# A change to a kernel

A Trainium2 kernel in raw Bass. Each change is traced through the code before it is run; then its result is given, and at the end why.

## The inputs

From the reference program:

~~~python
D_MODEL = 1024
BATCH = 1
SEQ = 512
DEPTH = 1
D_A = D_MODEL
CONV_A_WIDTH = 3
D_R = (D_MODEL * 5) // 4
N_RG_BLOCKS = 10
RG_BLOCK = D_R // N_RG_BLOCKS
CONV_R_WIDTH = 4
RG_C = 8.0
SPLITS = (D_A, 2 * D_A, 3 * D_A, 3 * D_A + D_R, 3 * D_A + 2 * D_R, 3 * D_A + 2 * D_R + D_MODEL)
D_IN = 3 * D_A + 2 * D_R + 2 * D_MODEL
N_EXPERTS = 16
N_GROUPS = 4
EXPERTS_PER_GROUP = N_EXPERTS // N_GROUPS
TOP_K = 2
D_FF_EXPERT = D_MODEL // 2
DN_ALPHA = (2.0 * DEPTH) ** 0.25
DN_BETA = (8.0 * DEPTH) ** -0.25
LN_EPS = 1e-5
kernel_name = 'hybrid_conv_rglru_grouped_moe_deepnorm'
_drawn_inputs = setup_inputs
def setup_inputs(seed: int = 0) -> dict:
    key = jax.random.key(seed)
    ks = jax.random.split(key, 24)
    def nrm(k, shape, scale):
        return jax.random.normal(k, shape, jnp.float32) * scale
    u = jax.random.uniform(ks[10], (DEPTH, D_R), jnp.float32, minval=0.9, maxval=0.999)
    p = u ** (1.0 / RG_C)
    rg_lambda = jnp.log(p) - jnp.log1p(-p)
    return {
        'x': nrm(ks[0], (BATCH, SEQ, D_MODEL), 1.0),
        'w_in': nrm(ks[1], (DEPTH, D_MODEL, D_IN), D_MODEL ** -0.5),
        'conv_a_w': nrm(ks[2], (DEPTH, CONV_A_WIDTH, D_A), CONV_A_WIDTH ** -0.5),
        'w_branch_a': nrm(ks[3], (DEPTH, D_A, D_MODEL), DN_BETA * D_A ** -0.5),
        'conv_r_w': nrm(ks[4], (DEPTH, CONV_R_WIDTH, D_R), CONV_R_WIDTH ** -0.5),
        'conv_r_b': nrm(ks[5], (DEPTH, D_R), 0.01),
        'w_rg_a': nrm(ks[6], (DEPTH, N_RG_BLOCKS, RG_BLOCK, RG_BLOCK), RG_BLOCK ** -0.5),
        'b_rg_a': nrm(ks[7], (DEPTH, N_RG_BLOCKS, RG_BLOCK), 0.01),
        'w_rg_x': nrm(ks[8], (DEPTH, N_RG_BLOCKS, RG_BLOCK, RG_BLOCK), RG_BLOCK ** -0.5),
        'b_rg_x': nrm(ks[9], (DEPTH, N_RG_BLOCKS, RG_BLOCK), 0.01),
        'rg_lambda': rg_lambda,
        'w_branch_r': nrm(ks[11], (DEPTH, D_R, D_MODEL), DN_BETA * D_R ** -0.5),
        'w_out': nrm(ks[12], (DEPTH, D_MODEL, D_MODEL), DN_BETA * D_MODEL ** -0.5),
        'ln1_g': 1.0 + nrm(ks[13], (DEPTH, D_MODEL), 0.02),
        'ln1_b': nrm(ks[14], (DEPTH, D_MODEL), 0.02),
        'w_router': nrm(ks[15], (D_MODEL, N_EXPERTS), D_MODEL ** -0.5),
        'b_router': nrm(ks[16], (N_EXPERTS,), 0.01),
        'w_exp_gate': nrm(ks[17], (DEPTH, N_EXPERTS, D_MODEL, D_FF_EXPERT), D_MODEL ** -0.5),
        'w_exp_up': nrm(ks[18], (DEPTH, N_EXPERTS, D_MODEL, D_FF_EXPERT), D_MODEL ** -0.5),
        'w_exp_down': nrm(ks[19], (DEPTH, N_EXPERTS, D_FF_EXPERT, D_MODEL), DN_BETA * D_FF_EXPERT ** -0.5),
        'ln2_g': 1.0 + nrm(ks[20], (DEPTH, D_MODEL), 0.02),
        'ln2_b': nrm(ks[21], (DEPTH, D_MODEL), 0.02),
    }
def setup_inputs(seed=0):
    import zlib
    import numpy as np
    out = dict(_drawn_inputs(seed))
    spreads = {}
    factors = {'b_rg_a': 84.043, 'b_rg_x': 32.393, 'ln2_g': 25.722, 'ln2_b': 23.947, 'conv_r_b': 2.717}
    for name, (base, spread) in spreads.items():
        noise = np.random.default_rng([zlib.crc32(name.encode()), seed]).standard_normal(out[name].shape)
        drawn = base * np.exp(spread * noise) if base else spread * noise
        out[name] = __import__('jax').numpy.asarray(drawn.astype(out[name].dtype))
    for name, factor in factors.items():
        out[name] = (out[name] * factor).astype(out[name].dtype)
    return out
~~~

## The kernel

This version passes the check below. Parts that the changes do not touch are left out, as marked.

~~~python
from contextlib import ExitStack
import concourse.bass as bass
from concourse import mybir
P = 128
F32 = mybir.dt.float32
F32R = mybir.dt.float32r
BF16 = mybir.dt.bfloat16
I32 = mybir.dt.int32
U32 = mybir.dt.uint32
ACT = mybir.ActivationFunctionType
ALU = mybir.AluOpType
AX = mybir.AxisListType.X
# ... lines 13 to 19 left out
        self.eng, self.sem, self.n = eng, sem, 0
    def link(self, ins):
        ins.then_inc(self.sem, 1)
        self.n = self.n + 1
        self.eng.wait_ge(self.sem, self.n)
# ... lines 25 to 30 left out
def trunk_moe(nc, x, w_in, conv_a_w, w_branch_a, conv_r_w, conv_r_b, w_rg_a, b_rg_a, w_rg_x, b_rg_x,
              rg_lambda, w_branch_r, w_out, ln1_g, ln1_b, w_router, b_router,
              w_exp_gate, w_exp_up, w_exp_down, ln2_g, ln2_b, out):
    _, S, D = x.shape
    DR = conv_r_b.shape[1]
    NE, DF = w_exp_gate.shape[1], w_exp_gate.shape[3]
    GRP = 4
    NG = NE // GRP
    KD, KR, KF = D // P, DR // P, DF // P
    TT = S // P
    ALPHA = 2.0 ** 0.25
    BLOCKS = NE + (2 * S - 1) // (P + 1)
    TRASH = S
# ... lines 44 to 64 left out
    x1d = nc.dram_tensor("x1d", (S + P, D), F32, kind="Internal").ap()
    acc = nc.dram_tensor("acc", (S + P, D), F32, kind="Internal").ap()
    tab = nc.dram_tensor("tab", (BLOCKS * P, 2), I32, kind="Internal").ap()
    with ExitStack() as ctx:
        base = (nc.sbuf_base + 31) // 32 * 32
        def at(name, kib, shape, dt=F32):
            return nc.alloc_sbuf_tensor_at(name, shape, dt, offset=base + int(kib * KIB))
        def sem(name):
            return ctx.enter_context(nc.semaphore(name))
# ... lines 74 to 102 left out
        x1 = at("x1", 186, [P, TT, D])
        ident = at("ident", 202, [P, P])
        before = at("before", 202.5, [P, P])
# ... lines 106 to 110 left out
        iota_e = at("iota_e", 204.9375, [P, NE])
        stat = at("stat", 206, [P, 48])
        dest = at("dest", 205.1875, [P, 2, TT], U32)
        ones_b = at("ones_b", 205.5, [P, P], BF16)
        before_b = at("before_b", 205.75, [P, P], BF16)
# ... lines 116 to 122 stand in the diff
        keys = at("keys", 205.34375, [P, 2, TT])
        tokid = at("tokid", 205.375, [P, TT, 2], BF16)
        r16 = [at(f"r16_{i}", 154 + 0.25 * i, [P, TT, NE]) for i in range(20)]
# ... lines 126 to 133 stand in the diff
        ln1_gb = at("ln1_gb", 96, [P, 2, D])
# ... lines 135 to 148 stand in the diff
        pairs = [ctx.enter_context(nc.psum_tensor(f"ps{n}", [P, 2, S], F32)) for n in "CDAB"]
        psC = pairs[0:2]
        psA, psB = ([pair[:, i, :] for i in range(2)] for pair in pairs[2:4])
        ps6 = [psC[0][:, 0, :], psC[0][:, 1, :], psC[1][:, 0, :], psC[1][:, 1, :], psB[0], psB[1]]
        back_ps = [pairs[2], pairs[2], pairs[0], pairs[1]]
# ... lines 154 to 157 left out
        masks = sem("masks")
        pool_step = sem("pool_step")
# ... lines 160 to 169 left out
        tile_done = sem("tile_done")
# ... lines 171 to 213 left out
        lmax_done = sem("lmax_done")
        exp_done = sem("exp_done")
        sel_done = sem("sel_done")
        pos_done = sem("pos_done")
        dest_done = sem("dest_done")
        plan_done = sem("plan_done")
        trash_zeroed = sem("trash_zeroed")
        tab_cleared = sem("tab_cleared")
        x1_stored = sem("x1_stored")
        acc_seeded = sem("acc_seeded")
# ... lines 224 to 226 left out
        pick_done = sem("pick_done")
# ... lines 228 to 231 left out
        e_landed = [sem(f"e_landed{s}") for s in range(6)]
        gu_hi = sem("gu_hi")
        gu_lo = sem("gu_lo")
        gu_used = sem("gu_used")
# ... lines 236 to 242 stand in the diff
        silu_done = sem("silu_done")
        h_done = sem("h_done")
        h_t = sem("h_t")
        h_h = sem("h_h")
        h_l = sem("h_l")
        y_evac = sem("y_evac")
        y_stored = sem("y_stored")
# ... lines 250 to 254 left out
        C_CR = lambda k, j: 3 * KD + k * KR + j
# ... lines 256 to 259 left out
        def load_expert(sp, b, s, expert=None, again=False):
# ... lines 261 to 276 left out
        def _(sp):
# ... lines 278 to 328 left out
            for n in range(HALVES * KD):
# ... lines 330 to 339 left out
                if n == 6:
                    for q, v in enumerate((ln1_g, ln1_b)):
                        sp.dma_start(ln1_gb[:, q, :], v.to_broadcast([P, D])).then_inc(ln1_landed, 16)
                if n in (7, 9, 11):
                    load_expert(sp, 0, (n - 1) // 2)
            for s in range(2):
                load_expert(sp, 1, s)
# ... lines 347 to 357 stand in the diff
            with sp.Fori(3, NE) as b:
                for s in range(4):
                    load_expert(sp, b, s, again=True)
# ... lines 361 to 365 left out
            more = sp.value_load(plan[0:1, 7:8], min_val=0, max_val=BLOCKS - NE)
            with sp.If(more > 0):
                with sp.Fori(0, more) as i:
# ... lines 369 to 371 left out
            for n, v in enumerate((ln2_g, ln2_b)):
                sp.dma_start(ln2_gb[:, n, :], v.to_broadcast([P, D])).then_inc(ln2_landed, 16)
            sp.wait_ge(y_stored, (more + NE) * 16)
            for t in range(TT):
                sp.dma_start(xa[:, t, :], acc[t * P:(t + 1) * P, :]).then_inc(got[t], 16)
# ... lines 377 to 381 left out
        def _(pool):
            nc.gpsimd.memset(ones[:], 1.0).then_inc(pool_step, 1)
            nc.gpsimd.memset(zero[:], 0.0).then_inc(pool_step, 1)
            nc.gpsimd.iota(iota_e[:], pattern=[[1, NE]], base=0, channel_multiplier=0,
                           allow_small_or_imprecise_dtypes=True).then_inc(pool_step, 1)
            nc.gpsimd.iota(slots[:], pattern=[[1, P]], base=0, channel_multiplier=0,
                           allow_small_or_imprecise_dtypes=True).then_inc(pool_step, 1)
            pool.wait_ge(pool_step, 4)
            nc.gpsimd.affine_select(out=ident[:], in_=ones[:], compare_op=ALU.is_equal, fill=0.0,
                                    base=0, pattern=[[-1, P]], channel_multiplier=1).then_inc(masks, 1)
            nc.gpsimd.affine_select(out=before[:], in_=ones[:], compare_op=ALU.is_gt, fill=0.0,
                                    base=0, pattern=[[1, P]], channel_multiplier=-1).then_inc(masks, 1)
            pool.wait_ge(masks, 2)
            nc.gpsimd.tensor_copy(before_b[:], before[:]).then_inc(masks, 1)
            nc.gpsimd.tensor_copy(ones_b[:], ones[:]).then_inc(masks, 1)
            for n in range(2):
                nc.gpsimd.iota(pick[:, n, :, 0], pattern=[[P, TT]], base=0,
                               channel_multiplier=1).then_inc(masks, 1)
            nc.gpsimd.iota(tokid[:, :, 0], pattern=[[0, TT]], base=0, channel_multiplier=1,
# ... lines 401 to 449 stand in the diff
                with pool.Fori(0, more) as i:
                    pool.wait_ge(y_stored, (i + NE) * 16)
                    pool.wait_ge(xe_t, i + NE)
# ... lines 453 to 460 stand in the diff
            for t in range(TT):
                pe.wait_ge(x_landed[t], 16)
                for k in range(KD):
                    mm = pe.transpose(pairs[t][:, k // 4, (k % 4) * P:(k % 4 + 1) * P],
                                      x1[:, t, k * P:(k + 1) * P], ident[:])
# ... lines 466 to 468 left out
            pe.transpose(psB[0][:, 0:NROW], rows[0:NROW, :], ident[0:NROW, 0:NROW]).then_inc(chan_t, 1)
# ... lines 470 to 478 left out
            def tile(N, p, bank, moving, K=KD, ready=None):
                pe.wait_ge(w_lo, N + 1)
                product(bank, (whi[p], wlo[p]), moving, K, ready).then_inc(tile_done, 1)
# ... lines 482 to 553 left out
            def warm(n, bank=psB[1]):
                for _ in range(n):
                    pe.matmul(bank, ehi[0][:, 0, 0:P], ehi[0][:, 0, :], start=True, stop=True)
# ... lines 557 to 580 left out
            warm(5)
            router(0)
            warm(3)
            x1_back(1)
            warm(5)
            router(1)
            warm(12)
            x1_back(2)
            warm(3)
            x1_back(3)
# ... lines 591 to 597 stand in the diff
                for q in range(t):
                    pe.matmul(psB[1][:, t * NE:(t + 1) * NE], ones_b[:], sel[:, q, :],
                              start=(q == 0), stop=False)
                pe.matmul(psB[1][:, t * NE:(t + 1) * NE], before_b[:], sel[:, t, :], start=(t == 0), stop=True)
            for q in range(TT):
# ... lines 603 to 615 stand in the diff
                for s in range(4):
                    if s % 2 == 0 and not first:
                        pe.wait_ge((silu_done, h_done)[s // 2], b)
# ... lines 619 to 633 left out
            def down(b, first=False):
                pe.wait_ge(h_l, b + 1)
                for s in range(2):
                    if not first:
                        pe.wait_ge(y_evac, b * 2 + (s - 1))
                    pe.wait_ge(d_lo, b * 2 + (s + 1))
                    for k in range(KF):
                        pe.matmul(psB[s], hT_hi[:, k, :], ehi[4 + s][:, k, :], start=(k == 0), stop=False)
                        pe.matmul(psB[s], hT_hi[:, k, :], elo[4 + s][:, k, :], start=False, stop=False)
                        mm = pe.matmul(psB[s], hT_lo[:, k, :], ehi[4 + s][:, k, :], start=False,
                                       stop=(k == KF - 1))
                    mm.then_inc(d_used, 1)
            warm(4, psB[0])
            for e in range(2):
                pe.wait_ge(by_done, e + 1)
                for t in range(TT):
# ... lines 650 to 670 stand in the diff
            down(NE - 1)
            pe.wait_ge(plan_done, 2)
# ... lines 673 to 679 stand in the diff
        @block.scalar
        def _(act):
            A = nc.scalar.activation
            def hi(N, p, K=KD, first=False):
                n, half = N
                act.wait_ge(w_landed[p], half * 16 + 16)
                if not first:
                    act.wait_ge(tile_done, n - 1)
                A(whi[p][:, 0:K, :], wst[p][:, 0:K, :], ACT.Copy).then_inc(w_hi, 1)
            for t in range(TT):
                act.wait_ge(xt_t, t + 1)
                A(xT_hi[:, :, t * P:(t + 1) * P], pairs[t][:].rearrange("p a (b c) -> p (a b) c", c=P),
                  ACT.Copy).then_inc(xt_hi, 1)
# ... lines 693 to 696 left out
            A(decay[:, 1, :], chan[:, C_LAM:C_LAM + KR], ACT.Abs).then_inc(decay_act, 1)
            act.wait_ge(decay_act, 1)
            A(decay[:, 2, :], decay[:, 1, :], ACT.Exp, scale=-1.0).then_inc(decay_act, 1)
            def conv_start(j, p, first=False):
                act.wait_ge(tile_done, j + 1)
# ... lines 702 to 705 left out
            def rg_round(j, p, first=False):
# ... lines 707 to 710 left out
                A(rg_hi[p][:], rg_st[p][:], ACT.Copy).then_inc(rgw_hi, 1)
# ... lines 712 to 743 left out
            with act.Fori(0, KD // 2) as i:
                for q in range(2):
                    j, m = 2 * i + q, 3 * q
                    N = lambda n: (6 * i + (N_A + m + n), 3 * i + (N_A + m + n) // 2)
                    act.wait_ge(tile_done, 6 * i + (N_A + m + 1))
                    act.wait_ge(v_done, j)
                    A(tmp[0][:], ps6[m], ACT.Copy).then_inc(c_read, 1)
# ... lines 751 to 754 left out
                    A(tmp[2][:], tmp[1][:], ACT.Identity, bias=0.0, scale=_col(chan, C_CA(2, 0), j)).then_inc(t_start, 1)
                    if q == 0:
                        A(tf[:, ds(i * QC, QC)], zf[:, ds(i * QC, QC)], ACT.Tanh, scale=-0.5)
                        A(zf[:, ds(i * QC, QC)], zf[:, ds(i * QC, QC)], ACT.Exp).then_inc(a_done, 1)
# ... lines 759 to 764 stand in the diff
                    act.wait_ge(tile_done, 2 * i + (N_BA + p + 1))
                    A(_tile(ya, 2 * i + p), psA[p], ACT.Copy).then_inc(ya_done, 1)
                    hi((2 * i + (N_BA + p + 2), i + (N_BA + p + 2) // 2), p)
                    if p == 0:
                        act.wait_ge(a_done, i + 1)
                        A(tf[:, ds(i * QC, QC)], tf[:, ds(i * QC, QC)], ACT.Sqrt).then_inc(sq_done, 1)
            act.wait_ge(bt_done, 4)
            with act.Fori(0, KR // 2) as i:
                for p in range(2):
                    j = 2 * i + p
                    act.wait_ge(tile_done, 2 * i + (N_YR + p + 1))
                    act.wait_ge(hg_done, 2 * i)
                    A(yr[p][:], psB[p], ACT.Copy).then_inc(y_sq, 1)
                    hi((2 * i + (N_YR + p + 2), i + (N_YR + p + 2) // 2), p)
                    act.wait_ge(y_q, j + 1)
                    A(tmp[2][:], tmp[1][:], ACT.Sigmoid, scale=GELU_S * GELU_A).then_inc(y_sig, 1)
            def hg_round(j):
                act.wait_ge(hg_done, j + 1)
                A(_tile(hg_hi, j), _tile(ibuf, j), ACT.Copy).then_inc(hg_h, 1)
            act.wait_ge(hg_done, KR)
            with act.Fori(0, KD // 2) as i:
                for p in range(2):
                    act.wait_ge(tile_done, 2 * i + (N_GA + p + 1))
                    act.wait_ge(m_done, 2 * i + p)
                    A(tmp[6][:], psA[p], ACT.Sigmoid).then_inc(ga_read, 1)
# ... lines 790 to 793 left out
            def gr(i, last):
                for p in range(2):
                    act.wait_ge(tile_done, 2 * i + (N_GR + p + 1))
                    A(_tile(sgr, 2 * i + p), psB[p], ACT.Sigmoid).then_inc(gr_read, 1)
# ... lines 798 to 817 left out
            def e_round_part(s, part):
                act.wait_ge(e_landed[s], 16)
                h = slice(2 * part, 2 * part + 2)
                ins = A(ehi[s][:, h, :], est[s][:, h, :], ACT.Copy)
# ... lines 822 to 827 left out
            for n in range(HALVES * KD):
                N, h, j = N_O + n, n // KD, n % KD
                act.wait_ge(tile_done, N + 1)
                if N + 2 < N_END:
                    q = (n + 2) % 3
                    act.wait_ge(w_landed[q], ((N_O // 2 if q < 2 else 0) + (n + 2) // 3 + 1) * 16)
                    A(whi[n % 2][:, 0:KD, :], wst[q][:, 0:KD, :], ACT.Copy).then_inc(w_hi, 1)
                A(yT[:, j, h * SH:(h + 1) * SH], psB[n % 2][:, 0:SH], ACT.Copy).then_inc(yT_done, 1)
# ... lines 836 to 841 left out
            act.wait_ge(tile_done, N_END)
# ... lines 843 to 850 left out
            act.wait_ge(lmax_done, 1)
            A(r16[1][:], r16[0][:], ACT.Exp).then_inc(exp_done, 1)
            def rows_round(b, first=False):
                act.wait_ge(xe_t, b + 1)
                if not first:
                    act.wait_ge(gu_used, b * 4)
                A(xe_hi[:], psC[0][:].rearrange("p a (k c) -> p (a k) c", c=P), ACT.Copy).then_inc(xe_h, 1)
            def silu(b, first=False):
# ... lines 859 to 861 left out
                A(sg[:], psA[0], ACT.Silu).then_inc(silu_done, 1)
            def hidden_round(b, first=False):
                act.wait_ge(h_t, b + 1)
# ... lines 865 to 880 stand in the diff
                rows_round(b + 1)
                e_round(b + 1, 2)
                e_round(b + 1, 3)
# ... lines 884 to 894 stand in the diff
            y_out(NE - 2, 0)
            hidden_round(NE - 1)
            e_round(NE - 1, 5)
            y_out(NE - 2, 1)
            for s in range(2):
                y_out(NE - 1, s)
            act.wait_ge(plan_done, 2)
            more = act.value_load(plan[0:1, 7:8], min_val=0, max_val=BLOCKS - NE)
            with act.If(more > 0):
                with act.Fori(0, more) as i:
# ... lines 905 to 908 left out
                    silu(b)
                    for s in range(2):
                        e_round(b, 4 + s)
# ... lines 912 to 918 stand in the diff
        @block.vector
        def _(dve):
            V = nc.vector
            chain = Chain(dve, dve_step)
            def lo(N, p, K=KD):
                dve.wait_ge(w_hi, N + 1)
                V.tensor_tensor(wlo[p][:, 0:K, :], wst[p][:, 0:K, :], whi[p][:, 0:K, :],
                                ALU.subtract).then_inc(w_lo, 1)
            for t in range(TT):
                dve.wait_ge(xt_hi, t + 1)
                V.tensor_tensor(xT_lo[:, :, t * P:(t + 1) * P],
                                pairs[t][:].rearrange("p a (b c) -> p (a b) c", c=P),
                                xT_hi[:, :, t * P:(t + 1) * P], ALU.subtract).then_inc(xt_lo, 1)
# ... lines 932 to 934 left out
            V.tensor_copy(chan[:, 0:NROW], psB[0][:, 0:NROW]).then_inc(chan_ready, 1)
            lo(1, 1)
            dve.wait_ge(decay_act, 2)
            e, s1, s2, acc = (decay[:, n, :] for n in (2, 3, 4, 5))
# ... lines 939 to 951 left out
            def rg_rest(j, p):
                dve.wait_ge(rgw_hi, j + 1)
                V.tensor_tensor(rg_lo[p][:], rg_st[p][:], rg_hi[p][:], ALU.subtract).then_inc(rgw_lo, 1)
            def conv_rest(j, p):
                dve.wait_ge(xc_start, j + 1)
                for k in (2, 1, 0):
                    d = 3 - k
                    ins = V.scalar_tensor_tensor(xc[p][:, d:S], psA[p][:, 0:S - d], _col(chan, C_CR(k, 0), j),
# ... lines 960 to 1083 left out
            def e_rest_part(s, part):
                dve.wait_ge(gu_hi, s + 1)
                h = slice(2 * part, 2 * part + 2)
                ins = V.tensor_tensor(elo[s][:, h, :], est[s][:, h, :], ehi[s][:, h, :], ALU.subtract)
                if part == 1:
                    ins.then_inc(gu_lo, 1)
            def residual(t):
                dve.wait_ge(y_t, t + 1)
                for h in range(2):
                    ins = V.scalar_tensor_tensor(x1[:, t, h * S:(h + 1) * S], x1[:, t, h * S:(h + 1) * S],
# ... lines 1094 to 1098 left out
            def variance(u, n, count, eps=LN_EPS):
                dve.wait_ge(stats_done, count)
                for v in range(u, u + n):
                    ins = V.bn_aggr(stat[:, 24 + 2 * v:26 + 2 * v],
                                    stat[:, 12 * v:12 * v + 12].rearrange("p (a c) -> p a c", c=6))
                chain.link(ins)
                for v in range(u, u + n):
                    ins = V.tensor_scalar(stat[:, 28 + v:29 + v], stat[:, 25 + 2 * v:26 + 2 * v], eps, 0.25,
                                          ALU.add, ALU.mult)
                ins.then_inc(var_done, 1)
            def rstd(u, n, count):
                dve.wait_ge(std_done, count)
                chain.link(V.reciprocal(stat[:, 32 + u:32 + u + n], stat[:, 30 + u:30 + u + n]))
                for v in range(u, u + n):
                    ins = V.scalar_tensor_tensor(stat[:, 34 + v:35 + v], stat[:, 32 + v:33 + v],
# ... lines 1114 to 1117 left out
            def scale_rows(row, src, u, gb, done):
                chain.link(V.scalar_tensor_tensor(row, src, stat[:, 24 + 2 * u:25 + 2 * u], gb[:, 0, :],
                                                  ALU.subtract, ALU.mult))
                V.scalar_tensor_tensor(row, row, stat[:, 38 + u:39 + u], gb[:, 1, :],
                                       ALU.mult, ALU.add).then_inc(done, 1)
            for n in range(HALVES * KD):
                if N_O + n + 2 < N_END:
                    dve.wait_ge(w_hi, N_O + n + 3)
                    V.tensor_tensor(wlo[n % 2][:, 0:KD, :], wst[(n + 2) % 3][:, 0:KD, :],
                                    whi[n % 2][:, 0:KD, :], ALU.subtract).then_inc(w_lo, 1)
# ... lines 1128 to 1138 left out
            for u in range(2):
                scale_rows(x1[:, u, :], x1[:, u, :], u, ln1_gb, x1_done)
            for u in range(2):
                residual(2 + u)
                dve.wait_ge(res_done, 3 + u)
                moments(_halves(x1[:, 2 + u, :], S), u)
            variance(0, 2, 8)
            rstd(0, 2, 2)
            for u in range(2):
                scale_rows(x1[:, 2 + u, :], x1[:, 2 + u, :], u, ln1_gb, x1_done)
            dve.wait_ge(x1_done, TT)
            for s in (2, 3, 4):
# ... lines 1151 to 1206 stand in the diff
            chain.link(ins)
            dve.wait_ge(pos_done, 1)
            cnt, ext, inc, bb = (r16[n][:, 0, :] for n in (9, 10, 11, 12))
            pos, row = r16[13], r16[14]
            at_pos = psB[1][:, 0:TT * NE].rearrange("p (t e) -> p t e", e=NE)
            for e in range(2):
                V.tensor_tensor(keys[:, e, :], keys[:, e, :], at_pos[:, :, e], ALU.add).then_inc(key_done, 1)
            for e in range(2):
                dve.wait_ge(key_done, e + 1)
                for t in range(TT):
                    ins = V.tensor_scalar(chosen_by[:, e, t, :], slots[:], keys[:, e, t:t + 1], None, ALU.is_equal)
                ins.then_inc(by_done, 1)
            V.tensor_copy(pos[:], at_pos)
            chain.link(V.tensor_copy(cnt, psB[1][:, TT * NE:(TT + 1) * NE]))
            for e in range(2):
                dve.wait_ge(pick_t, e + 1)
                V.tensor_scalar(pick0[:, e:e + 1], psA[e][:, 0:1], psA[e][:, 1:2],
                                None, ALU.add).then_inc(pick_done, 1)
            chain.link(V.tensor_scalar(ext, cnt, float(P), None, ALU.is_gt))
            for n in range(2, TT):
                chain.link(V.scalar_tensor_tensor(ext, cnt, float(n * P), ext, ALU.is_gt, ALU.add))
            chain.link(V.tensor_tensor_scan(inc, ones[:, 0:NE], ext, 0.0, ALU.mult, ALU.add))
            tt(bb, inc, ext, ALU.subtract)
            tt(bb, bb, iota_e[:], ALU.subtract)
            V.tensor_scalar(row[:], pos[:], float(P), None, ALU.is_ge)
            chain.link(V.tensor_scalar(bb, bb, float(P), float((NE - 1) * P), ALU.mult, ALU.add))
# ... lines 1233 to 1246 stand in the diff
            chain.link(V.tensor_scalar(owner, owner, float(NE - 1), None, ALU.min))
            chain.link(V.tensor_copy(plan[:, 0:more_n], owner))
            V.tensor_copy(plan[:, 7:8], inc[:, NE - 1:NE]).then_inc(plan_done, 2)
            e_rest(0, 5)
            def rows_rest(b):
                dve.wait_ge(xe_h, b + 1)
                V.tensor_tensor(xe_lo[:], psC[0][:].rearrange("p a (k c) -> p (a k) c", c=P), xe_hi[:],
                                ALU.subtract).then_inc(xe_l, 1)
            def hidden(b, first=False):
# ... lines 1256 to 1259 left out
                V.tensor_tensor(hb[:], sg[:], psA[1], ALU.mult).then_inc(h_done, 1)
            def hidden_rest(b):
                dve.wait_ge(h_h, b + 1)
                V.tensor_tensor(hT_lo[:], psC[1][:, 0, :].rearrange("p (k c) -> p k c", c=P), hT_hi[:],
                                ALU.subtract).then_inc(h_l, 1)
            rows_rest(0)
            def turn(b, prev=True, first=False):
                e_rest(b + 1, 0)
                e_rest(b + 1, 1)
                hidden(b, first)
                rows_rest(b + 1)
                e_rest(b + 1, 2)
                e_rest(b + 1, 3)
                if prev:
                    e_rest(b, 4)
                    e_rest(b, 5)
                hidden_rest(b)
# ... lines 1277 to 1338 left out
~~~

## The check

Each version is built for the chip and then run in the instruction-level simulator with its race detector on. The run must end, and the outputs must be finite and agree with the reference within bounds. A version can fail by a data race, a semaphore race, a deadlock, NaN or inf, wrong values, a read of memory that it has not written, or a refusal by the build. The simulator fills memory that was never written with NaN and refuses most reads of bytes that still belong to an earlier tile.

## Change 1, to the kernel above

~~~diff
--- before.py
+++ after.py
@@ -116,7 +116,7 @@
         slots = at("slots", 206.25, [P, P], BF16)
         pick = at("pick", 206.5, [P, 2, TT, 2], I32)
         lists = at("lists", 206.625, [P, BLOCKS, 2], I32)
-        vacant = at("vacant", 207, [P, BLOCKS, 2], I32)
+        vacant = at("vacant", 102.5, [P, P, 2], I32)
         plan = at("plan", 205.25, [P, 8], I32)
         pick0 = at("pick0", 205.28125, [P, 2], U32)
         cur = at("cur", 205.3125, [P, 2], I32)
@@ -126,8 +126,8 @@
         r4 = [at(f"r4_{i}", 159.5 + 0.0625 * i, [P, TT, NG]) for i in range(8)]
         r1 = [at(f"r1_{i}", 160 + 0.015625 * 2 * i, [P, TT]) for i in range(16)]
         sel = at("sel", 161, [P, TT, NE], BF16)
-        r6 = at("r6", 161.25, [P, TT, NG, 6])
-        onehot = at("onehot", 155.25, [P, 2, TT, NE])
+        won_e = at("won_e", 162, [P, TT * NG, 12])
+        won_g = at("won_g", 161.25, [P, TT, 12])
         chosen = at("chosen", 155.75, [P, 2, TT, NE])
         rowsum = at("rowsum", 161.75, [P, 2, TT])
         x1T = at("x1T", 138, [P, TT, KD, P])
@@ -135,14 +135,14 @@
         est = [at(f"est{s}", 8 * s, [P, 4, DF]) for s in range(6)]
         ehi = [at(f"ehi{s}", o, [P, 4, DF], F32R) for s, o in enumerate([48, 56, 64, 72, 108, 170])]
         elo = [at(f"elo{s}", o, [P, 4, DF], F32R) for s, o in enumerate([80, 88, 96, 116, 124, 178])]
-        xe = at("xe", 138, [P, D])
+        xe = [at("xe0", 138, [P, D]), at("xe1", 132, [P, D])]
         xe_hi = at("xe_hi", 142, [P, KD, P], F32R)
         xe_lo = at("xe_lo", 146, [P, KD, P], F32R)
         sg = at("sg", 150, [P, DF])
         hb = at("hb", 152, [P, DF])
         hT_hi = at("hT_hi", 154, [P, KF, P], F32R)
         hT_lo = at("hT_lo", 156, [P, KF, P], F32R)
-        yb = at("yb", 158, [P, D])
+        yb = [at("yb0", 158, [P, D]), at("yb1", 104, [P, D])]
         ln2_gb = at("ln2_gb", 162, [P, 2, D])
         chosen_by = at("chosen_by", 152, [P, 2, TT, P], BF16)
         xa = at("xa", 0, [P, TT, D])
@@ -236,7 +236,8 @@
         d_hi = sem("d_hi")
         d_lo = sem("d_lo")
         d_used = sem("d_used")
-        xe_landed = sem("xe_landed")
+        xe_landed = [sem(f"xe_landed{p}") for p in range(2)]
+        more_landed = sem("more_landed")
         xe_t = sem("xe_t")
         xe_h = sem("xe_h")
         xe_l = sem("xe_l")
@@ -347,11 +348,9 @@
             for t in range(TT):
                 sp.wait_ge(x1_done, t + 1)
                 sp.dma_start(x1d[t * P:(t + 1) * P, :], x1[:, t, :]).then_inc(x1_stored, 16)
+            for t in range(TT):
+                sp.dma_start(acc[t * P:(t + 1) * P, :], x1[:, t, :]).then_inc(acc_seeded, 16)
             for s in range(2, 6):
-                if s == 5:
-                    sp.wait_ge(xe_landed, 16)
-                    for t in range(TT):
-                        sp.dma_start(acc[t * P:(t + 1) * P, :], x1[:, t, :]).then_inc(acc_seeded, 16)
                 load_expert(sp, 1, s)
             for s in range(4):
                 load_expert(sp, 2, s)
@@ -401,49 +400,50 @@
                            allow_small_or_imprecise_dtypes=True).then_inc(masks, 1)
             nc.gpsimd.iota(tokid[:, :, 1], pattern=[[P, TT]], base=0, channel_multiplier=0,
                            allow_small_or_imprecise_dtypes=True).then_inc(masks, 1)
-            nc.gpsimd.iota(vacant[:, :, 0], pattern=[[0, BLOCKS]], base=TRASH,
-                           channel_multiplier=1).then_inc(masks, 1)
+            nc.gpsimd.iota(vacant[:, :, 0], pattern=[[1, P]], base=TRASH,
+                           channel_multiplier=0).then_inc(masks, 1)
             nc.gpsimd.memset(vacant[:, :, 1], 0).then_inc(masks, 1)
             pool.wait_ge(masks, 10)
+            pool.wait_ge(tile_done, 20)
+            pool.dma_start(tab.rearrange("(b p) w -> b p w", p=P), vacant[0:BLOCKS]).then_inc(tab_cleared, 16)
             for dram in (acc, x1d):
                 pool.dma_start(dram[S:S + P, :], zero[:]).then_inc(trash_zeroed, 16)
-            pool.dma_start(tab.rearrange("(b p) w -> p b w", p=P), vacant[:]).then_inc(tab_cleared, 16)
             pool.wait_ge(tab_cleared, 16)
             pool.wait_ge(trash_zeroed, 32)
-            def gather(idx, most=S - 1):
-                pool.indirect_dma_start(out=xe[:], out_offset=None, in_=x1d,
+            def gather(b, idx, most=S - 1):
+                pool.indirect_dma_start(out=xe[b % 2][:], out_offset=None, in_=x1d,
                                         in_offset=bass.IndirectOffsetOnAxis(ap=idx, axis=0),
-                                        bounds_check=most, oob_is_err=False).then_inc(xe_landed, 16)
-            def scatter_add(idx, n_before):
-                pool.wait_ge(y_evac, n_before * 2 + 2)
-                if not (isinstance(n_before, int) and n_before == 0):
-                    pool.wait_ge(y_stored, n_before * 16)
+                                        bounds_check=most, oob_is_err=False).then_inc(xe_landed[b % 2], 16)
+            def scatter_add(b, idx):
+                pool.wait_ge(y_evac, b * 2 + 2)
+                if b > 0:
+                    pool.wait_ge(y_stored, b * 16)
                 pool.sem_inc(pool_step, 1)
                 pool.indirect_dma_start(out=acc, out_offset=bass.IndirectOffsetOnAxis(ap=idx, axis=0),
-                                        in_=yb[:], in_offset=None, compute_op=ALU.add).then_inc(y_stored, 16)
+                                        in_=yb[b % 2][:], in_offset=None, compute_op=ALU.add).then_inc(y_stored, 16)
             pool.wait_ge(x1_stored, 16 * TT)
             pool.wait_ge(pick_done, 1)
-            gather(pick0[:, 0:1])
-            pool.wait_ge(dest_done, 1)
+            gather(0, pick0[:, 0:1])
+            pool.wait_ge(pick_done, 2)
+            gather(1, pick0[:, 1:2])
+            pool.wait_ge(dest_done, 2)
             for n in range(2):
                 for t in range(TT):
                     pool.indirect_dma_start(
                         out=tab, out_offset=bass.IndirectOffsetOnAxis(ap=dest[:, n, t:t + 1], axis=0),
                         in_=pick[:, n, t, :], in_offset=None).then_inc(scat, 16)
-                if n == 0:
-                    pool.wait_ge(xe_t, 1)
-                    pool.wait_ge(pick_done, 2)
-                    gather(pick0[:, 1:2])
             pool.wait_ge(scat, 16 * 2 * TT)
             pool.dma_start(lists[:], tab.rearrange("(b p) w -> p b w", p=P)).then_inc(lists_landed, 16)
             pool.wait_ge(lists_landed, 16)
-            pool.wait_ge(acc_seeded, 16 * TT)
             for b in range(2, NE):
-                pool.wait_ge(xe_t, b)
-                gather(lists[:, b, 0:1].bitcast(U32))
-                scatter_add(lists[:, b - 2, 0:1].bitcast(U32), b - 2)
-            for b in range(NE - 2, NE):
-                scatter_add(lists[:, b, 0:1].bitcast(U32), b)
+                pool.wait_ge(xe_t, b - 1)
+                gather(b, lists[:, b, 0:1].bitcast(U32))
+                if b == 2:
+                    pool.wait_ge(acc_seeded, 16 * TT)
+                if b >= 4:
+                    scatter_add(b - 4, lists[:, b - 4, 0:1].bitcast(U32))
+            for b in range(NE - 4, NE):
+                scatter_add(b, lists[:, b, 0:1].bitcast(U32))
             pool.wait_ge(plan_done, 2)
             more = pool.value_load(plan[0:1, 7:8], min_val=0, max_val=BLOCKS - NE)
             with pool.If(more > 0):
@@ -453,8 +453,15 @@
                     pool.dma_start(cur[:], tab[ds(i * P + NE * P, P), :]).then_inc(cur_landed, 16)
                     pool.wait_ge(cur_landed, i * 16 + 16)
                     pool.sem_inc(pool_step, 1)
-                    gather(cur[:, 0:1].bitcast(U32), None)
-                    scatter_add(cur[:, 0:1].bitcast(U32), i + NE)
+                    pool.indirect_dma_start(out=xe[0][:], out_offset=None, in_=x1d,
+                                            in_offset=bass.IndirectOffsetOnAxis(ap=cur[:, 0:1].bitcast(U32), axis=0)
+                                            ).then_inc(more_landed, 16)
+                    pool.wait_ge(y_evac, i * 2 + (2 * NE + 2))
+                    pool.wait_ge(y_stored, (i + NE) * 16)
+                    pool.sem_inc(pool_step, 1)
+                    pool.indirect_dma_start(out=acc, out_offset=bass.IndirectOffsetOnAxis(ap=cur[:, 0:1].bitcast(U32),
+                                                                                          axis=0),
+                                            in_=yb[0][:], in_offset=None, compute_op=ALU.add).then_inc(y_stored, 16)
         @block.tensor
         def _(pe):
             pe.wait_ge(masks, 2)
@@ -591,7 +598,7 @@
             router(2)
             warm(2)
             router(3)
-            warm(30)
+            warm(9)
             pe.wait_ge(sel_done, 1)
             pe.wait_ge(masks, 8)
             for t in range(TT):
@@ -603,13 +610,13 @@
                 mm = pe.matmul(psB[1][:, TT * NE:(TT + 1) * NE], ones_b[:], sel[:, q, :],
                                start=(q == 0), stop=(q == TT - 1))
             mm.then_inc(pos_done, 1)
-            def rows_t(b):
-                pe.wait_ge(xe_landed, b * 16 + 16)
+            def rows_t(b, p, landed, count):
+                pe.wait_ge(landed, count)
                 if not (isinstance(b, int) and b == 0):
                     pe.wait_ge(xe_l, b)
                 for k in range(KD):
                     mm = pe.transpose(psC[0][:, k // 4, (k % 4) * P:(k % 4 + 1) * P],
-                                      xe[:, k * P:(k + 1) * P], ident[:])
+                                      xe[p][:, k * P:(k + 1) * P], ident[:])
                 mm.then_inc(xe_t, 1)
             def gate_up(b, first=False):
                 pe.wait_ge(xe_l, b + 1)
@@ -650,21 +657,25 @@
                     mm = pe.matmul(psA[e][:, 0:2], chosen_by[:, e, t, :], tokid[:, t, :],
                                    start=(t == 0), stop=(t == TT - 1))
                 mm.then_inc(pick_t, 1)
-            warm(24, psB[0])
-            rows_t(0)
+            warm(14, psB[0])
+            rows_t(0, 0, xe_landed[0], 16)
             warm(9, psB[0])
             gate_up(0, first=True)
-            rows_t(1)
+            rows_t(1, 1, xe_landed[1], 16)
             hidden_t(0, first=True)
             gate_up(1)
-            rows_t(2)
+            rows_t(2, 0, xe_landed[0], 32)
             down(0, first=True)
             hidden_t(1)
-            with pe.Fori(2, NE - 1) as b:
+            def turn(b, p, landed, count):
                 gate_up(b)
-                rows_t(b + 1)
+                rows_t(b + 1, p, landed, count)
                 down(b - 1)
                 hidden_t(b)
+            with pe.Fori(1, NE // 2 - 1) as i:
+                turn(2 * i, 1, xe_landed[1], i * 16 + 16)
+                turn(2 * i + 1, 0, xe_landed[0], i * 16 + 32)
+            turn(NE - 2, 1, xe_landed[1], NE // 2 * 16)
             gate_up(NE - 1)
             down(NE - 2)
             hidden_t(NE - 1)
@@ -673,7 +684,7 @@
             more = pe.value_load(plan[0:1, 7:8], min_val=0, max_val=BLOCKS - NE)
             with pe.If(more > 0):
                 with pe.Fori(0, more) as i:
-                    rows_t(i + NE)
+                    rows_t(i + NE, 0, more_landed, i * 16 + 16)
                     gate_up(i + NE)
                     hidden_t(i + NE)
                     down(i + NE)
@@ -759,6 +770,7 @@
                     hi(N(4), m % 2)
                     act.wait_ge(u_done, j + 1)
                     A(_tile(u_hi, j), tmp[3][:], ACT.Copy).then_inc(u_h, 1)
+            act.wait_ge(tab_cleared, 16)
             act.wait_ge(trash_zeroed, 32)
             with act.Fori(0, KD // 2) as i:
                 for p in range(2):
@@ -865,16 +877,16 @@
                 if not first:
                     act.wait_ge(d_used, b * 2)
                 A(hT_hi[:], psC[1][:, 0, :].rearrange("p (k c) -> p k c", c=P), ACT.Copy).then_inc(h_h, 1)
-            def y_out(b, s, first=False):
+            def y_out(b, s):
                 act.wait_ge(d_used, b * 2 + (s + 1))
-                if first:
+                if b < 2:
                     act.wait_ge(lists_landed, 16)
                 else:
-                    act.wait_ge(y_stored, b * 16)
-                A(yb[:, s * DF:(s + 1) * DF], psB[s], ACT.Copy,
+                    act.wait_ge(y_stored, b * 16 - 16)
+                A(yb[b % 2][:, s * DF:(s + 1) * DF], psB[s], ACT.Copy,
                   scale=lists[:, b, 1:2].bitcast(F32)).then_inc(y_evac, 1)
             rows_round(0, first=True)
-            def turn(b, prev=True, first=False, first_prev=False):
+            def turn(b, prev=True, first=False):
                 e_round(b + 1, 0)
                 e_round(b + 1, 1)
                 silu(b, first)
@@ -884,11 +896,10 @@
                 for s in range(2):
                     if prev:
                         e_round(b, 4 + s)
-                        y_out(b - 1, s, first_prev)
+                        y_out(b - 1, s)
                 hidden_round(b, first)
             turn(0, prev=False, first=True)
-            turn(1, first_prev=True)
-            for b in range(2, NE - 1):
+            for b in range(1, NE - 1):
                 turn(b)
             silu(NE - 1)
             e_round(NE - 1, 4)
@@ -912,7 +923,7 @@
                     hidden_round(b)
                     act.wait_ge(d_used, b * 2 + 2)
                     act.wait_ge(y_stored, b * 16)
-                    A(yb[:], pairs[3][:].rearrange("p a s -> p (a s)"), ACT.Copy,
+                    A(yb[0][:], pairs[3][:].rearrange("p a s -> p (a s)"), ACT.Copy,
                       scale=lists[:, ds(b, 1), 1].bitcast(F32)).then_inc(y_evac, 2)
             for t in range(TT):
                 _std(act, 2 + t, var_done, std_done, stat, t % 2, 1)
@@ -1151,56 +1162,39 @@
                 e_rest(0, s)
             dve.wait_ge(small_landed, 32)
             def b16(v):
-                return v[:].unsqueeze(2).to_broadcast([P, TT, NE])
+                return v.unsqueeze(2).to_broadcast([P, TT, NE])
             def tt(o, a, b, op):
                 chain.link(V.tensor_tensor(o, a, b, op))
             def red(o, a, op):
                 chain.link(V.tensor_reduce(o, a, AX, op))
             ex, iota3 = r16[1], iota_e[:].unsqueeze(1).to_broadcast([P, TT, NE])
+            lb, inside = r16[2], r16[4]
+            def beats(o, v):
+                o = o[:].rearrange("p g (a b) -> p g a b", b=4)
+                for d, mine, other in ((1, o[:, :, 0:3, 0], o[:, :, 0:3, 3]),
+                                       (2, o[:, :, 0:2, 1], o[:, :, 1:3, 2]),
+                                       (3, o[:, :, 0:1, 2], o[:, :, 2:3, 1])):
+                    V.tensor_tensor(mine, v[:, :, 0:4 - d], v[:, :, d:4], ALU.is_ge)
+                    ins = V.tensor_tensor(other, v[:, :, d:4], v[:, :, 0:4 - d], ALU.is_gt)
+                chain.link(ins)
+            def fours(v):
+                return v[:].rearrange("p t (g e) -> p (t g) e", e=GRP)
             dve.wait_ge(logit_done, TT)
-            tt(r16[0][:], psB[0][:, 0:TT * NE].rearrange("p (t e) -> p t e", e=NE),
+            tt(lb[:], psB[0][:, 0:TT * NE].rearrange("p (t e) -> p t e", e=NE),
                brow[:].unsqueeze(1).to_broadcast([P, TT, NE]), ALU.add)
-            red(r1[0][:], r16[0][:], ALU.max)
-            V.tensor_tensor(r16[0][:], r16[0][:], b16(r1[0]), ALU.subtract).then_inc(lmax_done, 1)
+            red(r1[0][:], lb[:], ALU.max)
+            V.tensor_tensor(r16[0][:], lb[:], b16(r1[0][:]), ALU.subtract).then_inc(lmax_done, 1)
+            beats(won_e, fours(lb))
+            red(r16[3][:].rearrange("p t e -> p (t e)"), won_e[:].rearrange("p g (e c) -> p (g e) c", c=3), ALU.add)
+            chain.link(V.tensor_scalar(inside[:], r16[3][:], 1.5, None, ALU.is_ge))
             dve.wait_ge(exp_done, 1)
-            red(r1[1][:], ex[:], ALU.add)
-            chain.link(V.reciprocal(r1[2][:], r1[1][:]))
-            pr = r16[2]
-            tt(pr[:], ex[:], b16(r1[2]), ALU.mult)
-            g4 = pr[:].rearrange("p t (g e) -> p t g e", e=GRP)
-            score = r4[0]
-            V.tensor_tensor(r6[:, :, :, 0:3], g4[:, :, :, 0:3], g4[:, :, :, 1:4], ALU.add)
-            V.tensor_tensor(r6[:, :, :, 3:5], g4[:, :, :, 0:2], g4[:, :, :, 2:4], ALU.add)
-            tt(r6[:, :, :, 5:6], g4[:, :, :, 0:1], g4[:, :, :, 3:4], ALU.add)
-            red(score[:], r6[:], ALU.max)
-            def first_of(o, idx, vals, width, best, scratch):
-                bb = best[:].unsqueeze(2).to_broadcast([P, TT, width])
-                it = iota_e[:, 0:width].unsqueeze(1).to_broadcast([P, TT, width])
-                tt(scratch, vals, bb, ALU.is_lt)
-                chain.link(V.scalar_tensor_tensor(scratch, scratch, 99.0, it, ALU.mult, ALU.add))
-                red(idx[:], scratch, ALU.min)
-                tt(o, it, idx[:].unsqueeze(2).to_broadcast([P, TT, width]), ALU.is_equal)
-            red(r1[3][:], score[:], ALU.max)
-            first_of(r4[2][:], r1[4], score[:], NG, r1[3], r4[3][:])
-            pm, pw = r16[3], r16[4]
-            gm = r4[2][:].unsqueeze(3).to_broadcast([P, TT, NG, GRP])
-            V.tensor_scalar(r4[4][:], r4[2][:], -1.0, None, ALU.add)
-            tt(pw[:].rearrange("p t (g e) -> p t g e", e=GRP), g4, gm, ALU.mult)
-            tt(pm[:].rearrange("p t (g e) -> p t g e", e=GRP), pw[:].rearrange("p t (g e) -> p t g e", e=GRP),
-               r4[4][:].unsqueeze(3).to_broadcast([P, TT, NG, GRP]), ALU.add)
-            red(r1[5][:], pm[:], ALU.max)
-            oh1, oh2 = (onehot[:, n] for n in range(2))
-            first_of(oh1, r1[6], pm[:], NE, r1[5], chosen[:, 0])
-            chain.link(V.scalar_tensor_tensor(pm[:], oh1, -4.0, pm[:], ALU.mult, ALU.add))
-            red(r1[7][:], pm[:], ALU.max)
-            first_of(oh2, r1[8], pm[:], NE, r1[7], chosen[:, 0])
-            V.tensor_tensor(sel[:], oh1, oh2, ALU.add).then_inc(sel_done, 1)
-            tt(r1[9][:], r1[5][:], r1[7][:], ALU.add)
-            chain.link(V.reciprocal(r1[10][:], r1[9][:]))
-            dve.wait_ge(masks, 6)
-            for n in range(2):
-                chain.link(V.scalar_tensor_tensor(pick[:, n, :, 1].bitcast(F32), r1[5 + 2 * n][:], 1.0 / ALPHA, r1[10][:],
-                                                  ALU.mult, ALU.mult))
+            tt(r16[5][:], ex[:], inside[:], ALU.mult)
+            red(r4[0][:].rearrange("p t g -> p (t g)"), fours(r16[5]), ALU.add)
+            beats(won_g, r4[0])
+            red(r4[1][:].rearrange("p t g -> p (t g)"), won_g[:].rearrange("p t (g c) -> p (t g) c", c=3), ALU.add)
+            V.scalar_tensor_tensor(sel[:].rearrange("p t (g e) -> p (t g) e", e=GRP),
+                                   r4[1][:].rearrange("p t g -> p (t g)").unsqueeze(2).to_broadcast([P, TT * NG, GRP]),
+                                   2.5, fours(inside), ALU.is_ge, ALU.mult).then_inc(sel_done, 1)
             dve.wait_ge(sel_done, 1)
             for e in range(2):
                 ins = V.tensor_scalar(keys[:, e, :], sel[:, :, e], -1000.0, 1000.0, ALU.mult, ALU.add)
@@ -1233,14 +1227,27 @@
             tt(row[:], row[:], bb.unsqueeze(1).to_broadcast([P, TT, NE]), ALU.mult)
             tt(row[:], row[:], pos[:], ALU.add)
             chain.link(V.scalar_tensor_tensor(row[:], iota3, float(P), row[:], ALU.mult, ALU.add))
+            chain.link(V.scalar_tensor_tensor(row[:], row[:], 1.0, sel[:], ALU.add, ALU.mult))
+            V.tensor_reduce(rowsum[:, 0, :], row[:], AX, ALU.max)
+            red(r1[1][:], row[:], ALU.add)
+            chain.link(V.tensor_tensor(rowsum[:, 1, :], r1[1][:], rowsum[:, 0, :], ALU.subtract))
+            chain.link(V.tensor_scalar(dest[:], rowsum[:], -1.0, None, ALU.add))
+            paid = [r16[6], r16[7]]
+            tt(r16[8][:], ex[:], sel[:], ALU.mult)
+            tt(r16[3][:], row[:], b16(rowsum[:, 0, :]), ALU.is_equal)
+            tt(paid[0][:], r16[8][:], r16[3][:], ALU.mult)
+            tt(paid[1][:], r16[8][:], paid[0][:], ALU.subtract)
             for n in range(2):
-                ins = V.tensor_tensor(chosen[:, n], onehot[:, n], row[:], ALU.mult)
-            chain.link(ins)
-            red(rowsum[:], chosen[:], ALU.add)
-            V.tensor_copy(dest[:], rowsum[:]).then_inc(dest_done, 1)
+                V.tensor_reduce(r1[5 + n][:], paid[n][:], AX, ALU.add)
+            red(r1[7][:], r16[8][:], ALU.add)
+            chain.link(V.reciprocal(r1[8][:], r1[7][:]))
+            dve.wait_ge(masks, 6)
+            for n in range(2):
+                ins = V.scalar_tensor_tensor(pick[:, n, :, 1].bitcast(F32), r1[5 + n][:], 1.0 / ALPHA, r1[8][:],
+                                             ALU.mult, ALU.mult)
+            ins.then_inc(dest_done, 1)
             more_n = BLOCKS - NE
             below, owner = chosen[:].rearrange("p a t e -> p (a t) e")[:, 0:more_n], rowsum[:].rearrange("p a t -> p (a t)")[:, 0:more_n]
-            dve.wait_ge(dest_done, 1)
             tt(below, inc.unsqueeze(1).to_broadcast([P, more_n, NE]),
                iota_e[:, 0:more_n].unsqueeze(2).to_broadcast([P, more_n, NE]), ALU.is_le)
             red(owner, below, ALU.add)
~~~

### Trace

1. The diff, hunk by hunk.
 - `vacant` moves to 102.5 KiB as [P, P, 2].
 - `r6` and `onehot` go; `won_e` (162) and `won_g` (161.25) come.
 - `xe` and `yb` become pairs, at 138/132 and 158/104.
 - `xe_landed` becomes two semaphores; `more_landed` is new.
 - SP seeds `acc` straight after the `x1d` stores.
 - Pool: new `vacant` iota, `tile_done` 20 wait, tab clear with block on the partition dim, gathers by parity, `dest_done` waited at 2, scatter four blocks behind, extra loop written out.
 - PE: shorter `warm`, `rows_t` with parity and count, loop unrolled by two.
 - ACT: `tab_cleared` wait; `y_out` by parity with `y_stored` at `b * 16 - 16`.
 - DVE: routing rewritten with pairwise comparisons; `dest` and `pick` written later.

2. `vacant`. BLOCKS = 16 + 1023 // 129 = 23. The iota gives `vacant[b, p, 0]` = 512 + p, and the DMA sends partition b to rows b*128 + p of `tab`, which is the same trash row as before. Its bytes run from 102.5 to 103.5 KiB, inside `ln1_gb` and `elo[2]` (96 to 104). ACT now waits `tab_cleared` 16 before its branch-a output loop, well before the ln1 load at n == 6. Which earlier tensors sit at 102.5 KiB is in left-out lines, so no claim is made there. Can the new `pool.wait_ge(tile_done, 20)` block a cycle? ACT reaches its wait only after the `KD // 2` conv loop, whose six tiles per trip carry the count past 20, so no.

3. Gathers. Gather b increments `xe_landed[b % 2]`. Gather 2 waits `xe_t` 1, so rows 0 are transposed and `xe[0]` is free; gather 15 waits `xe_t` 14, so rows 13 have left `xe[1]`. Does PE count match?
 - Rows 0, 1, 2 wait 16, 16, 32.
 - At i = 1, rows 3 wait [1] at 32 (gathers 1 and 3), and rows 4 wait [0] at 48 (gathers 0, 2, 4).
 - At i = 6, rows 13 wait 112 (seven odd gathers), and rows 14 wait 128 (eight even ones).
 - `turn(NE - 2, ...)`: rows 15 wait [1] at 128, eight odd gathers.
 Each semaphore has one gather in flight at a time, as the Trainium skill's page "DMA: Bandwidth & Descriptors" advises when it warns that two DMAs in flight sharing a semaphore can satisfy a wait early.

4. `yb`. `y_out(2)` waits `y_stored` 16, so scatter 0 has left `yb[0]`; `y_out(15)` waits 224, so scatters 0 to 13 are done. Scatter b waits `y_evac` 2b + 2 and `y_stored` 16b, so accumulating scatters never overlap. Does the lag make a cycle? Scatter 0 sits after gather 4, which needs `xe_t` 3, from `rows_t(2)` in the prologue; `y_out(2)` is in ACT's `turn(3)`. No cycle by the lag itself. The extra loop waits `y_stored` (i + 16)*16, `xe_t` i + 16 and `y_evac` 2i + 34, and PE waits `more_landed` 16i + 16; these agree.

5. Seeding. The four seeds go to rows 0 to 511 of `acc`, the trash zero to rows 512 on. Pool waits `acc_seeded` 64 at b == 2, before the first scatter at b == 4. The removed SP wait on `xe_landed` protected no bytes that are visible.

6. Routing values. In `beats`, the flat slots are, for d = 1, mine 0, 4, 8 and other 3, 7, 11; for d = 2, 1, 5 and 6, 10; for d = 3, 2 and 9. With three slots per entry, entries 0 to 3 own 0-2, 3-5, 6-8 and 9-11, so all twelve are written and each goes to its owner. At least two wins marks the top two of a group; three wins marks the best group. `won_e` is 16*12*4 = 768 bytes, 162 to 162.75; `won_g` is 192 bytes, ending before `rowsum` at 161.75. `ln2_gb` lands there only at the end.

7. Late use of `r16`. `ex` (154.25) and `paid` (155.5, 155.75) lie under `hT_hi` (154 to 156). Can `hidden_round(0)` write while DVE still reads? It waits `h_t`, whose transposes take `hb`, which DVE produces by `hidden(0)`, behind the whole planning block in DVE's order. That closes it. `below` reuses `chosen` over `r16[7]` and `r16[8]` only after the linked reduces and the `recip`.

8. `dest_done`. Pool now has `pool.wait_ge(dest_done, 2)`. Who increments? The old `V.tensor_copy(dest[:], rowsum[:]).then_inc(dest_done, 1)` is removed. The new write of `dest` is `chain.link(V.tensor_scalar(dest[:], rowsum[:], -1.0, None, ALU.add))`, and `link` increments only the chain's own semaphore. The remaining line is `ins.then_inc(dest_done, 1)`, which stands at the level of `for n in range(2):`, not inside it. It runs once, on the second `pick` write, and adds 1. The total is 1.

9. Could a left-out line add the second? The former code waited `dest_done` at 1 on Pool and on DVE, with its one increment directly before DVE's wait. An earlier hidden increment would have let those waits pass before `dest` was written; a later one would have had no visible reader. `plan_done` reaches 2 through an explicit `then_inc(plan_done, 2)`; `dest_done` has no such form. The printed lines give 1.

10. Consequence. Gathers 0 and 1 are issued before the wait, so PE runs rows 0 and 1. Pool then stops, no pick goes to `tab`, `lists_landed` stays at 0, and gather 2 is never issued. PE stops at `rows_t(2)` on `xe_landed[0]` 32, ACT at `y_out(0)` on `lists_landed` 16, and SP at `y_stored`. Nothing can move Pool on.

11. Weighing. Parity counts, buffer reuse, seeding and the routing arithmetic close on their lines. The count of 1 against the wait for 2 is certain on every schedule. A clash of `vacant`, `xe1` or `yb1` with an unseen earlier tensor is only possible. The forecast is a hang with Pool at `dest_done`.

Verdict before the run: it deadlocks (chance of passing: 4 in 100).

### Result

The version deadlocked.

~~~text
DeadlockException: Deadlock detected!
simulate(): machine quiescent with 6 timeline(s) still parked — deadlock:
  The program has branches, so an instruction said to be still to come may never run.
  Core 0: PL is stuck at I-744 (RegisterMove, just before kernel.py:432): dest_done (Sem170) is 1 and must be >= 2. Everything found on this core that adds to it has run; DVE I-5589 (TensorScalarPtr, kernel.py:1246) is the last in program order.
  Core 0: SP is stuck at I-583 (DMACopy, kernel.py:276): gu_lo (Sem191) is 10 and must be >= 11. DVE I-5630 (TensorTensor, kernel.py:1094) adds 1 on each pass of its loop, and DVE is stuck in that loop at I-5646; 7 more instructions would add to it.
  Core 0: ACT is stuck at I-4216 (EventSemaphore, just before kernel.py:869): xe_t (Sem199) is 2 and must be >= 3. PE I-2889 (Matmult, kernel.py:618) would add 1, but comes 8 instructions after I-2881, where PE is stuck; 4 more instructions would add to it.
  Core 0: DVE is stuck at I-5646 (TensorTensor, kernel.py:1260): xe_h (Sem200) is 2 and must be >= 3. ACT I-4217 (Activation, kernel.py:869) would add 1, but comes 1 instruction after I-4216, where ACT is stuck; 14 more instructions would add to it.
  Core 0: PE is stuck at I-2881 (EventSemaphore, just before kernel.py:618): xe_landed0 (Sem196) is 16 and must be >= 32. PL I-773 (DMACopy, kernel.py:414) would add 16, but comes 19 instructions after I-744, where PL is stuck; 6 more instructions would add to it.
~~~

## Trying a fix

Step 8 found this fault: Pool waits for `dest_done` 2, while `ins.then_inc(dest_done, 1)` stands outside the `pick` loop, hence the message's value of 1 after its last increment at I-5589. Every other parked line follows from Pool. The increment belongs to each `pick` write, giving two.

~~~diff
--- before.py
+++ after.py
@@ -1246,5 +1246,5 @@
                 ins = V.scalar_tensor_tensor(pick[:, n, :, 1].bitcast(F32), r1[5 + n][:], 1.0 / ALPHA, r1[8][:],
                                              ALU.mult, ALU.mult)
-            ins.then_inc(dest_done, 1)
+                ins.then_inc(dest_done, 1)
             more_n = BLOCKS - NE
             below, owner = chosen[:].rearrange("p a t e -> p (a t) e")[:, 0:more_n], rowsum[:].rearrange("p a t -> p (a t)")[:, 0:more_n]
~~~

Each of the two `pick` writes now adds 1, so Pool passes at 2 with both weights written; `dest` was linked before them. No other printed wait uses `dest_done`. The new risk is what the hang hid: the four-block scatter lag, the paired `yb` and `xe` buffers, the extra loop and the routing values. Their counts and overlaps close on the printed lines, so a pass is likely. Chance of passing: 85 in 100.

The patched version passed the check.

The run confirms the missing increment: with one added per `pick` write, the version passes, though the patched version was not run on a chip. The patch cures the fault and gives up no overlap and no part of the change, since Pool still goes on only after the last `pick` write. The code shows another place, Pool's `pool.wait_ge(dest_done, 2)`: at 1 it would match the former single increment.

## Why change 1 failed

The deciding rule is that a `wait_ge` above the sum of all increments never passes; it comes from the code's counts and the message. Before the change the write of `dest` itself carried the one increment, and both Pool and DVE waited for 1. A chip would hang too by the same arithmetic (not run); the Trainium skill's page "Debugging Trainium Hangs" lists unsatisfiable semaphore waits among the causes of hangs.

The trace in hindsight. The forecast of a hang was right, and step 8 decided it.

Step 10 is false twice. "ACT at `y_out(0)` on `lists_landed` 16": in `turn(1)` `rows_round(2)` comes first, and ACT is stuck there on `xe_t`, 2 against 3. "SP at `y_stored`": SP is stuck at a DMACopy on `gu_lo`, 10 against 11. Step 7's "linked reduces" is false for the two `paid` reduces, which are bare `V.tensor_reduce` calls; the `red(r1[7][:], r16[8][:], ALU.add)` after them is linked.

Step 9 inferred that no left-out line increments `dest_done`; the message settles that. Step 11's doubt about unseen tensors under `vacant`, `xe1` and `yb1` is settled for the simulator by the patched version, which keeps those addresses.

To carry over. When a change moves or merges the instructions that signal a semaphore, or changes the count of a wait on it, count the `then_inc` calls that really run, noting whether each stands inside its loop or after it, and compare the sum with the threshold of each wait on it.
